# A change to a kernel

A Trainium2 kernel in Tile for eight cores. Each change is traced through the code before it is run; then its result is given, and at the end why.

## The inputs

From the reference program:

~~~python
D_MODEL = 1024
BATCH = 1
SEQ = 2048
DEPTH = 1
N_META = 16
SWA_HEADS = 8
SWA_KV_HEADS = 2
SWA_HEAD_DIM = 64
SWA_WIDTH = SWA_HEADS * SWA_HEAD_DIM
SWA_KV_WIDTH = SWA_KV_HEADS * SWA_HEAD_DIM
WINDOW = 128
GLA_HEADS = 4
GLA_WIDTH = D_MODEL - SWA_WIDTH
GLA_V_DIM = GLA_WIDTH // GLA_HEADS
GLA_K_DIM = GLA_V_DIM // 2
GLA_K_WIDTH = GLA_HEADS * GLA_K_DIM
GLA_GATE_RANK = 16
GLA_TAU = 16.0
GLA_CHUNK = 64
D_FF = ((8 * D_MODEL + 3 * 256 - 1) // (3 * 256)) * 256
LN_EPS = 1e-5
RMS_EPS = 1e-6
ALPHA = (2.0 * DEPTH) ** 0.25
BETA = (8.0 * DEPTH) ** -0.25
IN_SPLITS = (SWA_WIDTH, SWA_KV_WIDTH, SWA_KV_WIDTH,
             GLA_K_WIDTH, GLA_K_WIDTH, GLA_WIDTH,
             GLA_WIDTH, GLA_GATE_RANK)
D_IN = int(sum(IN_SPLITS))
NEG_INF = -1e30
kernel_name = "hymba_gla_swa_sink_alibi_deepnorm"
_drawn_inputs = setup_float32
def setup_float32(seed: int = 0) -> dict:
    key = jax.random.key(0)
    ks = jax.random.split(key, 20)
    f32 = jnp.float32
    nrm = lambda k, shape, s: jax.random.normal(k, shape, dtype=f32) * s
    col_scale = np.ones((D_IN,), dtype=np.float32)
    off = np.concatenate([[0], np.cumsum(IN_SPLITS)])
    col_scale[off[2]:off[3]] = BETA
    col_scale[off[5]:off[6]] = BETA
    return {
        "x": nrm(ks[0], (BATCH, SEQ, D_MODEL), 1.0),
        "meta_tokens": nrm(ks[1], (N_META, D_MODEL), 1.0),
        "ln_in_g": 1.0 + nrm(ks[2], (D_MODEL,), 0.02),
        "ln_in_b": nrm(ks[3], (D_MODEL,), 0.02),
        "w_in": nrm(ks[4], (DEPTH, D_MODEL, D_IN), D_MODEL ** -0.5) * jnp.asarray(col_scale),
        "b_in": nrm(ks[5], (DEPTH, D_IN), 0.02),
        "w_gate_lr2": nrm(ks[6], (DEPTH, GLA_GATE_RANK, GLA_K_WIDTH), GLA_GATE_RANK ** -0.5),
        "b_gate_lr2": nrm(ks[7], (DEPTH, GLA_K_WIDTH), 0.1),
        "attn_sinks": nrm(ks[8], (DEPTH, SWA_HEADS), 0.5),
        "gla_norm_g": 1.0 + nrm(ks[9], (DEPTH, GLA_V_DIM), 0.02),
        "w_out": nrm(ks[10], (DEPTH, D_MODEL, D_MODEL), BETA * D_MODEL ** -0.5),
        "ln1_g": 1.0 + nrm(ks[11], (DEPTH, D_MODEL), 0.02),
        "ln1_b": nrm(ks[12], (DEPTH, D_MODEL), 0.02),
        "w_ffn_gate": nrm(ks[13], (DEPTH, D_MODEL, D_FF), D_MODEL ** -0.5),
        "w_ffn_up": nrm(ks[14], (DEPTH, D_MODEL, D_FF), D_MODEL ** -0.5),
        "w_ffn_down": nrm(ks[15], (DEPTH, D_FF, D_MODEL), BETA * D_FF ** -0.5),
        "ln2_g": 1.0 + nrm(ks[16], (DEPTH, D_MODEL), 0.02),
        "ln2_b": nrm(ks[17], (DEPTH, D_MODEL), 0.02),
    }
def setup_float32(seed=0):
    import zlib
    import numpy as np
    out = dict(_drawn_inputs(seed))
    spreads = {}
    factors = {'meta_tokens': 3.889,
     'b_in': 4.463,
     'b_gate_lr2': 5.816,
     'attn_sinks': 8.0,
     'gla_norm_g': 8.0,
     'ln1_g': 2.723,
     'ln1_b': 2.767,
     'ln2_g': 2.86,
     'ln2_b': 2.874}
    for name, (base, spread) in spreads.items():
        noise = np.random.default_rng([zlib.crc32(name.encode()), seed]).standard_normal(out[name].shape)
        drawn = base * np.exp(spread * noise) if base else spread * noise
        out[name] = __import__('jax').numpy.asarray(drawn.astype(out[name].dtype))
    for name, factor in factors.items():
        out[name] = (out[name] * factor).astype(out[name].dtype)
    return out
def setup_inputs():
    return {k: jnp.asarray(v).astype(jnp.bfloat16) for k, v in setup_float32(0).items()}
~~~

## The kernel

This version passes the check below. Parts that the changes do not touch are left out, as marked.

~~~python
import numpy as np
import concourse.bass as bass
import concourse.tile as tile
from concourse import mybir
from concourse.libnrt import PhysicalAddress, get_dma_mask_from_physical, logical_to_physical_core_id
FP32 = mybir.dt.float32
BF16 = mybir.dt.bfloat16
AF = mybir.ActivationFunctionType
ALU = mybir.AluOpType
AX = mybir.AxisListType
ALPHA = 2.0 ** 0.25
LN_EPS = 1e-5
RMS_EPS = 1e-6
TAU = 16.0
# ... lines 15 to 17 left out
def kernel(tc, ins, outs):
# ... lines 19 to 21 left out
    b_in = ins["b_in"]
# ... lines 23 to 30 left out
    with ExitStack() as st:
        const = st.enter_context(tc.sbuf_pool(name="const", bufs=1))
# ... lines 33 to 39 left out
        h1T = const.tile([128, 8, 256], BF16, name="h1T")
        mix = st.enter_context(ExitStack())
        act = mix.enter_context(tc.sbuf_pool(name="act", bufs=1))
        wk = mix.enter_context(tc.sbuf_pool(name="wk", bufs=2))
        def mm_ps(name="mm"):
            return ps.tile([128, 512], FP32, name=name, tag="mm", bufs=6)
        def tp_ps(name="tp"):
            return ps.tile([128, 1024], BF16, name=name, tag="tp", bufs=2)
        ACTF = nc.scalar.activation
        man = ExitStack()
        man.enter_context(tc.manual_schedule(engines={ET.PE, ET.Activation, ET.DVE, ET.Pool}))
        every = act.tile([128, 8, 260], BF16, name="every")
        ccs = ExitStack()
        cc1 = ccs.enter_context(tc.collective(replica_groups=GROUPS, shared_outs=[every[:]], sems=1))
        warm = const.tile([128, 1], FP32, name="warm")
        nc.vector.memset(warm[:], 0.0)
        wz = const.tile([128, 512], BF16, name="wz")
        nc.vector.memset(wz[:], 0.0)
# ... lines 58 to 63 stand in the diff
        nc.vector.memset(neghalf[:], -0.5)
        vs = act.tile([128, 3, 2, 65], BF16, name="vs")
        nc.vector.memset(vs[:], 1.0)
        ad = [act.tile([128, 2, 2, 128], BF16, name=f"ad{hh}") for hh in range(2)]
        for hh in range(2):
            nc.vector.memset(ad[hh][64:128, :, :, 0:64], 0.0)
        sbd = act.tile([128, 2, 2, 128], BF16, name="sbd")
# ... lines 71 to 76 left out
        xm = act.tile([16, 1024], BF16, name="xm")
        xh = act.tile([128, 1024], BF16, name="xh")
# ... lines 79 to 82 left out
        nc.sync.dma_start(out=xh[:], in_=x[0, bass.ds(halo_off, 128), :])
        tab = const.tile([128, 16], FP32, name="tab")
        nc.sync.dma_start(out=tab[:], in_=table_d[bass.ds(pid, 1), :].to_broadcast([128, 16]))
        def rows(t, r0, n, src, eng=None):
            (eng or nc.scalar).dma_start(out=t[r0:r0 + n, :], in_=src.rearrange("(a p) -> a p", p=128))
        nc.scalar.dma_start(out=xm[:], in_=ins["meta_tokens"][:, :])
        rows(vra, 0, 8, ins["ln_in_g"][:])
# ... lines 90 to 95 stand in the diff
        def load_wi(a, b):
            nc.sync.dma_start(out=wi[:, :, a:b], in_=w_in_v[:, :, a:b])
# ... lines 98 to 110 stand in the diff
        nc.sync.dma_start(out=wo[:], in_=w_out.rearrange("(k p) c -> p k c", p=128))
        wgu = []
        wgu_src = [ins[nm][0].rearrange("(k p) f -> p k f", p=128) for nm in ("w_ffn_gate", "w_ffn_up")]
        def load_gu(c, t):
# ... lines 115 to 118 left out
        def gu_tile(name="wgu"):
            return wts.tile([128, 2, 8, 256], BF16, name=name, tag="wgu", bufs=4)
        for c in range(4):
            load_gu(c, gu_tile())
        g2 = const.tile([128, 1024], BF16, name="g2")
        b2 = const.tile([128, 1024], BF16, name="b2")
        nc.sync.dma_start(out=g2[:], in_=ins["ln2_g"][0:1, :].to_broadcast([128, 1024]))
        nc.sync.dma_start(out=b2[:], in_=ins["ln2_b"][0:1, :].to_broadcast([128, 1024]))
# ... lines 127 to 136 stand in the diff
        meta_o = (128, 0)
        for blk in range(2):
            p0, p1 = prev_c[blk]
            nc.gpsimd.iota(dist[:, blk, p0:p1], pattern=[[-1, 128]], base=128, channel_multiplier=1,
                           allow_small_or_imprecise_dtypes=True)
            nc.gpsimd.affine_select(out=dist[:, blk, p0:p1], in_=dist[:, blk, p0:p1], compare_op=ALU.is_gt,
                                    fill=1e30, base=0, pattern=[[1, 128]], channel_multiplier=-1)
# ... lines 144 to 146 left out
            nc.gpsimd.affine_select(out=dist[:, blk, c0:c1], in_=dist[:, blk, c0:c1], compare_op=ALU.is_ge,
                                    fill=1e30, base=0, pattern=[[-1, 128]], channel_multiplier=1)
# ... lines 149 to 152 left out
        bias = const.tile([128, 2, 8, 274], FP32, name="bias")
        def bias_mul(h, eng):
            if eng == 0:
                nc.vector.tensor_scalar(out=bias[:, :, h, :], in0=dist[:], scalar1=-(2.0 ** -(h + 1)), scalar2=None, op0=ALU.mult)
            else:
                nc.scalar.mul(out=bias[:, :, h, :], in_=dist[:], mul=-(2.0 ** -(h + 1)))
# ... lines 159 to 166 stand in the diff
        def pow_rs(rs, n=1):
            nc.gpsimd.tensor_tensor(out=rs, in0=rs, in1=neghalf[0:rs.shape[0], 0:n], op=ALU.pow)
        def ln_stats_dve(srcs, p, eps):
            stt = wk.tile([128, 2, 6], FP32, name="stt", tag="stt", bufs=4)
            for jj in range(2):
                nc.vector.bn_stats(out=stt[0:p, jj, :], in_=srcs[jj])
            mv = wk.tile([128, 2], FP32, name="mv", tag="mv", bufs=4)
            nc.vector.bn_aggr(out=mv[0:p, :], in_=stt[0:p].rearrange("p a b -> p (a b)"))
            rs = wk.tile([128, 1], FP32, name="rs", tag="rs", bufs=4)
            nc.vector.tensor_scalar(out=rs[0:p], in0=mv[0:p, 1:2], scalar1=eps, scalar2=None, op0=ALU.add)
            pow_rs(rs[0:p])
            return mv, rs
        pts = [act.tile([128, 274, 8], BF16, name=f"pt{b}") for b in range(2)]
        junk_v = pts[1][:].rearrange("p k h -> p (k h)")[:, 0:1024]
        def sums_act(src, p):
            mv = wk.tile([128, 2], FP32, name="mva", tag="mva", bufs=3)
            ACTF(out=junk_v[0:p], in_=src, func=AF.Identity, scale=1.0 / 1024, accum_out=mv[0:p, 0:1])
            ACTF(out=junk_v[0:p], in_=src, func=AF.Square, scale=1.0 / 32, accum_out=mv[0:p, 1:2])
            return mv
        def sums_fin(mv, p, eps):
            sq = wk.tile([128, 1], FP32, name="sq", tag="sq", bufs=3)
            nc.vector.tensor_tensor(out=sq[0:p], in0=mv[0:p, 0:1], in1=mv[0:p, 0:1], op=ALU.mult)
            rs = wk.tile([128, 1], FP32, name="rsa", tag="rsa", bufs=3)
            nc.vector.scalar_tensor_tensor(out=rs[0:p], in0=mv[0:p, 1:2], scalar=eps, in1=sq[0:p], op0=ALU.add, op1=ALU.subtract)
            pow_rs(rs[0:p])
            return rs
        def ln_apply(src, p, mv, rs):
            nc.vector.tensor_scalar(out=src, in0=src, scalar1=mv[0:p, 0:1], scalar2=rs[0:p, :],
                                    op0=ALU.subtract, op1=ALU.mult)
        def evac_affine(eng, out_ap, in_ap, g_ap, b_ap):
            if eng == 0:
                nc.vector.tensor_scalar(out=out_ap, in0=in_ap, scalar1=g_ap, scalar2=b_ap,
                                        op0=ALU.mult, op1=ALU.add)
            else:
                ACTF(out=out_ap, in_=in_ap, func=AF.Identity, bias=b_ap, scale=g_ap)
# ... lines 202 to 242 stand in the diff
            p = mm_ps()
            n = r1 - r0
            for k in KO:
                nc.tensor.matmul(p[0:m, 0:n], lhsT=wi[:, k, cols:cols + m], rhs=hT[:, k, r0:r1],
                                 start=(k == 0), stop=(k == 7))
# ... lines 248 to 257 stand in the diff
            if eng == 0:
                nc.vector.tensor_scalar(out=qT[:, t, :], in0=p[:, 0:256], scalar1=col(V_Q + t), scalar2=0.125,
                                        op0=ALU.add, op1=ALU.mult)
            else:
                ACTF(out=qT[:, t, :], in_=p[:, 0:256], func=AF.Identity, scale=0.125, bias=vce[:, t:t + 1])
        q_proj(0, 1)
        q_proj(1, 0)
        tpx = [tp_ps("tp_aux").rearrange("p (k c) -> p k c", k=4) for _ in range(2)]
        for k in range(8):
            nc.tensor.transpose(tpx[k // 4][:, k % 4, 128:144], xm[:, k * 128:(k + 1) * 128], ident[0:16, 0:16])
        for k in range(8):
            nc.tensor.transpose(tpx[k // 4][:, k % 4, 0:128], xh[:, k * 128:(k + 1) * 128], ident[:])
        for k in KO:
# ... lines 271 to 277 stand in the diff
        nc.gpsimd.tensor_scalar(out=nslp[:], in0=nsl[:], scalar1=tab[:, 0:1], scalar2=None, op0=ALU.mult)
        halo_m = const.tile([128, 1], FP32, name="halo_m")
        nc.gpsimd.tensor_scalar(out=halo_m[:], in0=tab[:, 1:2], scalar1=-1.0, scalar2=None, op0=ALU.mult)
        def bias_fix(h0, h1):
            nc.vector.tensor_scalar(out=bias[:, 0, h0:h1, 0:128], in0=bias[:, 0, h0:h1, 0:128],
                                    scalar1=halo_m[:], scalar2=None, op0=ALU.add)
            for blk in range(2):
                m0 = meta_o[blk]
                nc.gpsimd.tensor_tensor(out=bias[:, blk, h0:h1, m0:m0 + 16], in0=bias[:, blk, h0:h1, m0:m0 + 16],
                                        in1=nslp[:, h0:h1].unsqueeze(2).to_broadcast([128, h1 - h0, 16]), op=ALU.add)
                nc.gpsimd.tensor_copy(out=bias[:, blk, h0:h1, m0 + 16:m0 + 17], in_=sk[:, h0:h1].unsqueeze(2))
        bias_fix(0, 4)
        for h in (5, 6, 7):
            nc.gpsimd.tensor_scalar(out=bias[:, :, h, :], in0=dist[:], scalar1=-(2.0 ** -(h + 1)), scalar2=None, op0=ALU.mult)
        p = projT(2304, 128, 402, m=16)
        glT = act.tile([16, 274], BF16, name="glT")
        nc.vector.tensor_scalar(out=glT[:], in0=p[0:16, 0:274], scalar1=col(V_GL, 0, 16), scalar2=None, op0=ALU.add)
        kT = act.tile([128, 2, 402], BF16, name="kT")
        p = projT(512, 0, 402)
# ... lines 297 to 301 left out
        cs = act.tile([128, 2, 274], FP32, name="cs")
        for ct in range(2):
# ... lines 304 to 318 left out
        b128 = act.tile([128, 2, 2], FP32, name="b128")
        for par in range(2):
# ... lines 321 to 323 left out
        dms = []
        for ct in range(2):
# ... lines 326 to 330 left out
            dm = wk.tile([128, 4, 64], FP32, name="dm", tag="dm")
            nc.gpsimd.tensor_tensor(out=dm[:], in0=bc, in1=rf[:].to_broadcast([128, 4, 64]), op=ALU.subtract)
            nc.gpsimd.tensor_scalar(out=dm[:], in0=dm[:], scalar1=85.0 * TAU, scalar2=-85.0 * TAU, op0=ALU.min, op1=ALU.max)
            d1 = wk.tile([128, 2, 2, 64], FP32, name="d1", tag="d1")
# ... lines 335 to 339 left out
        def score(blk, h):
            kc = (0, 128)[blk]
            jq, par, g = h // 2, h % 2, h // 4
# ... lines 343 to 350 left out
        def scores(blk, g):
            for h in range(4 * g, 4 * g + 4):
                score(blk, h)
        at = {}
        def at_m(blk):
            m0 = meta_o[blk]
            tpm = tp_ps("tpm")
            nc.tensor.transpose(tpm[:, 0:128], pts[blk][:, m0:m0 + 16, :].rearrange("p k h -> p (k h)"), ident[:])
            ptm = wk.tile([128, 128], BF16, name="ptm", tag="ptm")
            ACTF(out=ptm[:], in_=tpm[:, 0:128], func=AF.Copy)
            at[blk, "m"] = ptm
            at[blk, "o"] = wk.tile([128, 512], BF16, name="osb", tag="osb")
        def chunks(blk):
            return (((0, 128), 0), ((146, 274), 1)) if blk == 0 else (((18, 146), 1), ((146, 274), 2))
        def at_t(blk, g):
            P = pts[blk]
            tpa = tp_ps("tpa")
            for ci, ((c0, c1), _) in enumerate(chunks(blk)):
                for t in range(4):
                    nc.tensor.transpose(tpa[:, ci * 512 + t * 128:ci * 512 + (t + 1) * 128], P[:, c0:c1, g * 4 + t], ident[:])
            pta = wk.tile([128, 2, 512], BF16, name="pta", tag="pta", bufs=2)
            if g == 0:
                nc.vector.tensor_copy(out=pta[:].rearrange("p a b -> p (a b)"), in_=tpa[:])
            else:
                nc.scalar.copy(out=pta[:].rearrange("p a b -> p (a b)"), in_=tpa[:])
            at[blk, g] = pta
        def at_v(blk, g):
            pta, ptm, osb, P, m0 = at[blk, g], at[blk, "m"], at[blk, "o"], pts[blk], meta_o[blk]
            o_ps = mm_ps("o_ps")
            for t in range(4):
                for ci in range(2):
                    nc.tensor.matmul(o_ps[:, t * 65:(t + 1) * 65], lhsT=pta[:, ci, t * 128:(t + 1) * 128],
                                     rhs=vs[:, chunks(blk)[ci][1], g, :], start=(t == 0 and ci == 0), stop=False, skip_group_check=True)
            nc.tensor.matmul(o_ps[:, 0:260], lhsT=ptm[:], rhs=vbd[:, g * 4:(g + 1) * 4, :].rearrange("p h d -> p (h d)"),
                             start=False, stop=True, skip_group_check=True)
            ov = o_ps[:, 0:260].rearrange("p (t d) -> p t d", t=4)
            den = wk.tile([128, 4, 1], FP32, name="den", tag="den")
            nc.vector.tensor_tensor(out=den[:], in0=ov[:, :, 64:65], in1=P[:, m0 + 16, g * 4:(g + 1) * 4].unsqueeze(2), op=ALU.add)
            nc.vector.reciprocal(out=den[:], in_=den[:])
            nc.vector.tensor_tensor(out=osb[:, g * 256:(g + 1) * 256].rearrange("p (t d) -> p t d", t=4), in0=ov[:, :, 0:64],
                                    in1=den[:].to_broadcast([128, 4, 64]), op=ALU.mult)
        def at_o(blk):
            osb = at[blk, "o"]
            tpo = tp_ps("tpo")
            for t in range(4):
                nc.tensor.transpose(tpo[:, t * 128:(t + 1) * 128], osb[:, t * 128:(t + 1) * 128], ident[:])
            ACTF(out=oT[:, 0:4, blk * 128:(blk + 1) * 128], in_=tpo[:, 0:512].rearrange("p (t q) -> p t q", t=4),
                 func=AF.Copy, scale=1.0 / ALPHA)
# ... lines 399 to 401 left out
        for ct in range(2):
# ... lines 403 to 407 left out
        nc.gpsimd.tensor_tensor(out=snd[:, 258:260].unsqueeze(2), in0=btot[:, :, 0:1], in1=snd[:, 256:258].unsqueeze(2), op=ALU.subtract)
        scores(0, 0)
        kgT = act.tile([128, 2, 274], BF16, name="kgT")
        for ct in range(2):
            p = projT(1024 + ct * 128, 128, 402)
            if ct == 0:
# ... lines 414 to 419 stand in the diff
            nc.vector.tensor_tensor(out=ks[:, ct, 18:274], in0=kgT[:, ct, 18:274], in1=e[:, 18:274], op=ALU.mult)
        q_proj(2, 0)
# ... lines 422 to 429 stand in the diff
            nc.vector.tensor_tensor(out=vg[:, tt, :], in0=p[:], in1=bb[:, 128:640], op=ALU.add)
        kst = act.tile([128, 2, 256], BF16, name="kst")
        kstm = act.tile([16, 256], BF16, name="kstm")
        tp = tp_ps("tp_ks")
        for tt in range(2):
# ... lines 435 to 437 left out
        for ct in range(2):
            nc.tensor.transpose(tp[0:16, 512 + ct * 128:512 + (ct + 1) * 128], ks[:, ct, 0:16], ident[:])
        nc.vector.tensor_copy(out=kst[:].rearrange("p a b -> p (a b)"), in_=tp[:, 0:512])
        nc.scalar.copy(out=kstm[:], in_=tp[0:16, 512:768])
# ... lines 442 to 453 left out
        for ct in range(2):
# ... lines 455 to 461 left out
        inc1 = cc1.remote_dma_broadcast_einops(every[:], snd[:], remote_sem=cc1.sems[0], repeat="R p f -> S p R f")
        cc1.wait_inc(cc1.sems[0], inc1, acquire=[every[:]])
        ccs.close()
        vgm = act.tile([16, 512], BF16, name="vgm")
        tp = tp_ps("tp_vm")
        for jx in range(4):
            nc.tensor.transpose(tp[0:16, jx * 128:(jx + 1) * 128], vmT[:, jx, :], ident[:])
        nc.tensor.transpose(tp[:, 512:640], vrT[:].rearrange("p k h -> p (k h)"), ident[:])
        nc.scalar.copy(out=vgm[:], in_=tp[0:16, 0:512])
        nc.vector.tensor_tensor(out=vbd[:, :, 0:64].rearrange("p (g t) d -> p g t d", g=2),
# ... lines 472 to 550 stand in the diff
            pv = p[:].rearrange("p (tt ct i) -> p tt ct i", tt=2, ct=2)
            for tt in range(2):
                o = tt * 128
                for ct in range(2):
                    nc.tensor.matmul(pv[0:64, tt, ct, 0:64], lhsT=km[hs, ct, o:o + 64], rhs=qm[hs, ct, o:o + 64], start=True, stop=True)
                    nc.tensor.matmul(pv[64:128, tt, ct, 64:128], lhsT=km[hs, ct, o + 64:o + 128], rhs=qm[hs, ct, o + 64:o + 128], start=True, stop=True)
                    nc.tensor.matmul(pv[0:64, tt, ct, 64:128], lhsT=x1[hs, ct, o:o + 64], rhs=x1[hs, ct, o + 64:o + 128], start=True, stop=True)
# ... lines 558 to 566 stand in the diff
            for ct in range(2):
                nc.tensor.matmul(p[:, ct * 128:(ct + 1) * 128], lhsT=x2[hs, ct, 0:128], rhs=x2[hs, ct, 128:256], start=True, stop=True)
# ... lines 569 to 601 stand in the diff
            for half in range(2):
                for j in range(4):
                    nc.tensor.matmul(pp[half][:, j * 128:(j + 1) * 128], lhsT=hT[:, half * 4 + j, own(tt)],
                                     rhs=ident[:], start=(j == 0), stop=False, skip_group_check=True)
# ... lines 606 to 612 left out
        def og_mm(tt):
# ... lines 614 to 623 left out
            for ct in range(2):
                nc.tensor.matmul(o_ps[:, ct * 256:(ct + 1) * 256], lhsT=qi[:, ct, tt * 128:(tt + 1) * 128],
                                 rhs=sbd[:, ct].rearrange("p h d -> p (h d)"), start=False, stop=True, skip_group_check=True)
        def og_norm(tt):
            o_ps = ogs[tt]
            p0f = pts[0][:].rearrange("p k h -> p (k h)")
            sq = p0f[:, 1024:2048].bitcast(FP32).rearrange("p (h d) -> p h d", h=4)
            ACTF(out=sq.rearrange("p h d -> p (h d)"), in_=o_ps[:], func=AF.Square, scale=128.0 ** -0.5)
# ... lines 632 to 639 stand in the diff
                nc.vector.scalar_tensor_tensor(out=og[:, hs], in0=o_ps[:, hs], scalar=rs4[:, h:h + 1], in1=sr[:, tt, hs],
                                               op0=ALU.mult, op1=ALU.mult)
            ogs[tt] = og
        def og_t(tt):
            og = ogs[tt]
            tp = tp_ps("tp_og")
# ... lines 646 to 652 stand in the diff
            stt = wk.tile([128, 2, 6], FP32, name="stt", tag="stt", bufs=4)
            for jj in range(2):
                nc.vector.bn_stats(out=stt[:, jj, :], in_=pp[jj][:])
            mv = wk.tile([128, 2], FP32, name="mv", tag="mv", bufs=4)
# ... lines 657 to 664 stand in the diff
            nc.vector.tensor_scalar(out=xn[:, 0:512], in0=pp[0][:], scalar1=mv[:, 0:1], scalar2=rs[:],
                                    op0=ALU.subtract, op1=ALU.mult)
            ACTF(out=xn[:, 512:1024], in_=pp[1][:], func=AF.Identity, bias=nmr[:], scale=rs[:])
        def ln1_b(tt):
            xn = xo[:, tt, :]
            tps = [tp_ps("tp_h1") for _ in range(2)]
# ... lines 671 to 675 left out
        def gate_up(f, c0, c1):
# ... lines 677 to 679 left out
            pu = mm_ps("pu")
            for gi, p in enumerate((pg, pu)):
                for k in KO:
                    nc.tensor.matmul(p[:, 0:n], lhsT=t[:, gi, k, jf * 128:(jf + 1) * 128], rhs=h1T[:, k, c0:c1],
                                     start=(k == 0), stop=(k == 7))
            sg = sgp.tile([128, 256], BF16, name="sg", tag="sg", bufs=3)
# ... lines 686 to 709 stand in the diff
        for f in range(SPLIT):
            gate_up(f, 0, 128)
            if f == 0:
                ln1_a(1)
            if f == 2:
                ln1_b(1)
# ... lines 716 to 719 left out
        act = st.enter_context(tc.sbuf_pool(name="ffn", bufs=1, reuse_waits="tile"))
        wk = st.enter_context(tc.sbuf_pool(name="wkf", bufs=2, reuse_waits="tile"))
# ... lines 722 to 733 left out
        with tc.collective(replica_groups=GROUPS, shared_outs=[evs[:]], sems=3) as cc:
            piece = 0
            for tt in range(2):
# ... lines 737 to 755 left out
                rs = wk.tile([128, 1], FP32, name="rs", tag="rs")
# ... lines 757 to 760 left out
                for half in range(2):
                    hs = slice(half * 512, (half + 1) * 512)
# ... lines 763 to 773 left out
                    for arm in tc.SwitchCoreId([mybir.EngineType.Pool, mybir.EngineType.SP], n=256):
                        rank = arm.logical % 8
                        base = arm.logical - rank
# ... lines 777 to 790 left out
~~~

## The check

Each version is built for the chip and then run in the instruction-level simulator with its race detector on. The run must end, and the outputs must be finite and agree with the reference within bounds. A version can fail by a data race, a semaphore race, a deadlock, NaN or inf, wrong values, a read of memory that it has not written, or a refusal by the build. The simulator fills memory that was never written with NaN and refuses most reads of bytes that still belong to an earlier tile. Tile gives a tile its slot at its first write; tiles of one tag take their slots in the order in which the code first writes them, while other ready work may be reordered; a deadlock over slots is found when the kernel is built. The race detector takes semaphore waits and drains, with what follows from them, as order. Queue order serves between TensorE's matmuls and transposes, except in the row-tile case below; on another engine it does not order a compute instruction's write after an earlier compute instruction's read, whatever the distance. It also counts as data races, when nothing orders them, two engines on one PSUM bank and 32-partition quadrant, reads included; two matmuls from different row tiles of one tiling mode into one bank and quadrant; and two Pool instructions in which different Q7 cores both read or both write the same 16 partitions, the cores being counted from each operand's start partition. A wait on an engine's compute instruction covers its earlier compute instructions. Most reads of SBUF or PSUM bytes last written under another tensor's name are refused, padding included.

## Change 1, to the kernel above

~~~diff
--- before.py
+++ after.py
@@ -58,6 +58,7 @@
         vra = const.tile([34, 128], BF16, name="vra")
         vrb = const.tile([32, 128], BF16, name="vrb")
         nc.vector.memset(vrb[:], 0.0)
+        vrc = const.tile([17, 128], BF16, name="vrc")
         hT = act.tile([128, 8, 402], BF16, name="hT")
         nc.vector.memset(hT[:, :, 144:146], 0.0)
         neghalf = const.tile([128, 4], FP32, name="neghalf")
@@ -90,6 +91,16 @@
         rows(vra, 8, 8, ins["ln_in_b"][:])
         rows(vra, 16, 18, b_in[0, 0:2304])
         ACTF(out=warm[:], in_=warm[:], func=AF.Softplus)
+        ident = const.tile([128, 128], BF16, name="ident")
+        nc.gpsimd.memset(ident[:], 0.0)
+        nc.gpsimd.affine_select(out=ident[:], in_=ident[:], compare_op=ALU.not_equal, fill=1.0,
+                                base=0, pattern=[[-1, 128]], channel_multiplier=1)
+        wg2 = const.tile([16, 256], BF16, name="wg2")
+        sk = const.tile([128, 8], BF16, name="sk")
+        nc.gpsimd.dma_start(out=vrb[0:1, 0:16], in_=b_in[0:1, 2304:2320])
+        nc.gpsimd.dma_start(out=wg2[:], in_=ins["w_gate_lr2"][0])
+        rows(vrb, 1, 2, ins["b_gate_lr2"][0, :], nc.gpsimd)
+        nc.gpsimd.dma_start(out=sk[:], in_=ins["attn_sinks"][0:1, :].to_broadcast([128, 8]))
         w_in = ins["w_in"]
         wi = wts.tile([128, 8, 2320], BF16, name="wi", tag="wi")
         w_in_v = w_in[0].rearrange("(k p) e -> p k e", p=128)
@@ -98,13 +109,12 @@
         load_wi(0, 256)
         load_wi(2304, 2320)
         load_wi(512, 768)
-        load_wi(1024, 1280)
+        load_wi(768, 1280)
         bb = const.tile([128, 1152], BF16, name="bb")
         nc.sync.dma_start(out=bb[:, 0:128], in_=b_in[0:1, 640:768].to_broadcast([128, 128]))
         load_wi(256, 512)
         load_wi(1280, 1792)
         nc.sync.dma_start(out=bb[:, 128:1152], in_=b_in[0:1, 1280:2304].to_broadcast([128, 1024]))
-        load_wi(768, 1024)
         load_wi(1792, 2304)
         wo = wts.tile([128, 8, 1024], BF16, name="wo")
         w_out = ins["w_out"][0]
@@ -127,10 +137,6 @@
         wgm = wts.tile([128, 4, 2, 8, 256], BF16, name="wgm", tag="wi")
         for c in range(4):
             load_gu(4 + c, wgm[:, c])
-        ident = const.tile([128, 128], BF16, name="ident")
-        nc.gpsimd.memset(ident[:], 0.0)
-        nc.gpsimd.affine_select(out=ident[:], in_=ident[:], compare_op=ALU.not_equal, fill=1.0,
-                                base=0, pattern=[[-1, 128]], channel_multiplier=1)
         dist = const.tile([128, 2, 274], FP32, name="dist")
         prev_c = ((0, 128), (18, 146))
         cur_c = ((146, 274), (146, 274))
@@ -159,8 +165,10 @@
         wps = mm_ps("wps")
         for i in range(18):
             nc.tensor.matmul(wps[:], lhsT=wz[:, 0:128], rhs=wz[:], start=True, stop=True)
-        V_LG, V_LB, V_Q, V_K, V_VS, V_QG, V_KG, V_VG, V_1G, V_1B, V_BG, V_GN, V_GL = 0, 8, 16, 20, 21, 22, 24, 26, 34, 42, 50, 52, 53
+        V_LG, V_LB, V_Q, V_K, V_VS, V_QG, V_KG, V_VG, V_GL, V_BG, V_GN, V_1G, V_1B = 0, 8, 16, 20, 21, 22, 24, 26, 34, 35, 37, 38, 46
         vca = const.tile([128, 34], FP32, name="vca")
+        vce = const.tile([128, 6], FP32, name="vce")
+        vcg = const.tile([128, 2], FP32, name="vcg")
         vcb = const.tile([128, 20], FP32, name="vcb")
         def col(i, p0=0, p1=128, n=1):
             return vca[p0:p1, i:i + n] if i < 34 else vcb[p0:p1, i - 34:i - 34 + n]
@@ -202,41 +210,34 @@
         xs = [xo[:, t, :] for t in range(2)]
         mask8 = const.tile([128, 8], FP32, name="mask8")
         nc.vector.tensor_reduce(out=mask8[:], in_=ident[:].rearrange("p (k h) -> p h k", h=8), axis=AX.X, op=ALU.add)
-        mv_m = sums_act(xm[:], 16)
+        lnm = ln_stats_dve([xm[:, 0:512], xm[:, 512:1024]], 16, LN_EPS)
         bias_mul(3, 1)
         ln0 = ln_stats_dve([xs[0][:, 0:512], xs[0][:, 512:1024]], 128, LN_EPS)
         mv_1 = sums_act(xs[1], 128)
-        mv_h = sums_act(xh[:], 128)
         bias_mul(4, 1)
-        rs_m = sums_fin(mv_m, 16, LN_EPS)
-        bias_mul(0, 0)
-        rs_1 = sums_fin(mv_1, 128, LN_EPS)
-        ln_apply(xs[0], 128, *ln0)
+        ln_apply(xm[:], 16, *lnm)
         vca_ps = ps.tile([128, 1024], BF16, name="vca_ps", tag="mm", bufs=6)
         nc.tensor.transpose(vca_ps[:, 0:34], vra[:], ident[0:34, 0:34])
         nc.vector.tensor_copy(out=vca[:], in_=vca_ps[:, 0:34])
+        ln_apply(xs[0], 128, *ln0)
         tpo_ = [tp_ps("tp_own").rearrange("p (k c) -> p k c", k=4) for _ in range(2)]
         def tpose_own(t):
             for k in range(8):
                 nc.tensor.transpose(tpo_[k // 4][:, k % 4, t * 128:(t + 1) * 128], xs[t][:, k * 128:(k + 1) * 128], ident[:])
         tpose_own(0)
-        rs_h = sums_fin(mv_h, 128, LN_EPS)
+        rs_1 = sums_fin(mv_1, 128, LN_EPS)
+        lnh = ln_stats_dve([xh[:, 0:512], xh[:, 512:1024]], 128, LN_EPS)
         ln_apply(xs[1], 128, mv_1, rs_1)
         tpose_own(1)
-        ln_apply(xm[:], 16, mv_m, rs_m)
-        ln_apply(xh[:], 128, mv_h, rs_h)
+        rows(vrc, 0, 1, ins["gla_norm_g"][0, :], nc.gpsimd)
+        rows(vrc, 1, 8, ins["ln1_g"][0, :], nc.gpsimd)
+        rows(vrc, 9, 8, ins["ln1_b"][0, :], nc.gpsimd)
+        nc.vector.tensor_scalar(out=vce[:], in0=vca[:, 16:22], scalar1=0.125, scalar2=None, op0=ALU.mult)
+        nc.vector.tensor_scalar(out=vcg[:], in0=vca[:, V_QG:V_QG + 2], scalar1=0.125, scalar2=None, op0=ALU.mult)
         KO = (0, 4, 1, 5, 2, 6, 3, 7)
         for k in KO:
             evac_affine(k // 4, hT[:, k, 146:402], tpo_[k // 4][:, k % 4, :], col(V_LG + k), col(V_LB + k))
-        wg2 = const.tile([16, 256], BF16, name="wg2")
-        sk = const.tile([128, 8], BF16, name="sk")
-        nc.gpsimd.dma_start(out=vrb[19:20, 0:16], in_=b_in[0:1, 2304:2320])
-        nc.gpsimd.dma_start(out=wg2[:], in_=ins["w_gate_lr2"][0])
-        rows(vrb, 16, 2, ins["b_gate_lr2"][0, :], nc.gpsimd)
-        rows(vrb, 18, 1, ins["gla_norm_g"][0, :], nc.gpsimd)
-        rows(vrb, 0, 8, ins["ln1_g"][0, :], nc.gpsimd)
-        rows(vrb, 8, 8, ins["ln1_b"][0, :], nc.gpsimd)
-        nc.gpsimd.dma_start(out=sk[:], in_=ins["attn_sinks"][0:1, :].to_broadcast([128, 8]))
+        ln_apply(xh[:], 128, *lnh)
         bias_mul(1, 0)
         bias_mul(2, 0)
         def projT(cols, r0, r1, m=128):
@@ -248,10 +249,6 @@
             return p
         def own(tt):
             return slice(146 + tt * 128, 146 + (tt + 1) * 128)
-        vce = const.tile([128, 6], FP32, name="vce")
-        nc.vector.tensor_scalar(out=vce[:], in0=vca[:, 16:22], scalar1=0.125, scalar2=None, op0=ALU.mult)
-        vcg = const.tile([128, 2], FP32, name="vcg")
-        nc.vector.tensor_scalar(out=vcg[:], in0=vca[:, V_QG:V_QG + 2], scalar1=0.125, scalar2=None, op0=ALU.mult)
         qT = act.tile([128, 4, 256], BF16, name="qT")
         def q_proj(t, eng):
             p = projT(t * 128, 146, 402)
@@ -271,7 +268,7 @@
             evac_affine(k // 4, hT[:, k, 0:144], tpx[k // 4][:, k % 4, 0:144], col(V_LG + k), col(V_LB + k))
         vcb_ps = tp_ps("vcb_ps")
         nc.tensor.transpose(vcb_ps[:, 0:32], vrb[:], ident[0:32, 0:32])
-        nc.vector.tensor_copy(out=vcb[:], in_=vcb_ps[:, 0:20])
+        nc.vector.tensor_copy(out=vcb[:, 0:3], in_=vcb_ps[:, 0:3])
         nbg = act.tile([128, 2], FP32, name="nbg")
         nc.vector.tensor_scalar(out=nbg[:], in0=col(V_BG, n=2), scalar1=-1.0, scalar2=None, op0=ALU.mult)
         nslp = const.tile([128, 8], FP32, name="nslp")
@@ -414,6 +411,16 @@
                 ACTF(out=kgT[:, ct, :], in_=p[:, 0:274], func=AF.Identity, bias=col(V_KG + ct))
             else:
                 nc.vector.tensor_scalar(out=kgT[:, ct, :], in0=p[:, 0:274], scalar1=col(V_KG + ct), scalar2=None, op0=ALU.add)
+        qgT = act.tile([128, 2, 256], BF16, name="qgT")
+        def qg_proj(ct, eng):
+            p = projT(768 + ct * 128, 146, 402)
+            if eng == 0:
+                nc.vector.tensor_scalar(out=qgT[:, ct, :], in0=p[:, 0:256], scalar1=col(V_QG + ct), scalar2=0.125,
+                                        op0=ALU.add, op1=ALU.mult)
+            else:
+                ACTF(out=qgT[:, ct, :], in_=p[:, 0:256], func=AF.Identity, scale=0.125, bias=vcg[:, ct:ct + 1])
+        qg_proj(0, 1)
+        qg_proj(1, 0)
         for ct in range(2):
             e = es[ct]
             nc.vector.tensor_tensor(out=ks[:, ct, 0:16], in0=kgT[:, ct, 0:16], in1=e[:, 0:16], op=ALU.mult)
@@ -422,8 +429,48 @@
         q_proj(3, 1)
         bias_fix(4, 8)
         scores(0, 1)
+        qi = act.tile([128, 2, 256], BF16, name="qi")
+        qm = act.tile([128, 2, 256], BF16, name="qm")
+        km = act.tile([128, 2, 256], BF16, name="km")
+        x1 = act.tile([128, 2, 256], BF16, name="x1")
+        x2 = act.tile([128, 2, 256], BF16, name="x2")
+        def decays(ct):
+            b = cs[:, ct, 18:274]
+            kk = kgT[:, ct, 18:274]
+            dm, d1 = dms[ct]
+            dmf = dm[:].rearrange("p c t -> p (c t)")
+            e1 = wk.tile([128, 256], BF16, name="e1", tag="e1")
+            ACTF(out=e1[:], in_=dmf, func=AF.Exp, scale=-1.0 / TAU)
+            nc.vector.tensor_tensor(out=qm[:, ct, :], in0=qgT[:, ct, :], in1=e1[:], op=ALU.mult)
+            e2 = wk.tile([128, 256], BF16, name="e2", tag="e2")
+            ACTF(out=e2[:], in_=dmf, func=AF.Exp, scale=1.0 / TAU)
+            nc.vector.tensor_tensor(out=km[:, ct, :], in0=kk, in1=e2[:], op=ALU.mult)
+            e3 = wk.tile([128, 256], BF16, name="e3", tag="e3")
+            e3v = e3[:].rearrange("p (h c t) -> p h c t", h=2, c=2)
+            for par in range(2):
+                ACTF(out=e3v[:, :, par, :], in_=d1[:, :, par, :], func=AF.Exp, scale=(1 - 2 * par) / TAU)
+            for par, src in ((0, kk), (1, qgT[:, ct, :])):
+                v = lambda a: a.rearrange("p (h c t) -> p h c t", h=2, c=2)[:, :, par, :]
+                nc.vector.tensor_tensor(out=v(x1[:, ct, :]), in0=v(src), in1=v(e3[:]), op=ALU.mult)
+            e4 = wk.tile([128, 256], BF16, name="e4", tag="e4")
+            for par in range(2):
+                sl = slice(par * 128, (par + 1) * 128)
+                ACTF(out=e4[:, sl], in_=b[:, sl], func=AF.Exp, scale=(1 - 2 * par) / TAU, bias=b128[:, ct, par:par + 1])
+            nc.vector.tensor_tensor(out=x2[:, ct, 0:128], in0=kk[:, 0:128], in1=e4[:, 0:128], op=ALU.mult)
+            nc.vector.tensor_tensor(out=x2[:, ct, 128:256], in0=qgT[:, ct, 128:256], in1=e4[:, 128:256], op=ALU.mult)
+            e = wk.tile([128, 256], BF16, name="ei", tag="ei")
+            ACTF(out=e[:], in_=b, func=AF.Exp, scale=-1.0 / TAU)
+            nc.gpsimd.tensor_tensor(out=qi[:, ct, :], in0=qgT[:, ct, :], in1=e[:], op=ALU.mult)
+        vcc_ps = tp_ps("vcc_ps")
+        nc.tensor.transpose(vcc_ps[:, 0:17], vrc[:], ident[0:17, 0:17])
+        nc.vector.tensor_copy(out=vcb[:, 3:20], in_=vcc_ps[:, 0:17])
+        causal = const.tile([128, 128], FP32, name="causal")
+        nc.gpsimd.memset(causal[:], 1.0)
+        nc.gpsimd.affine_select(out=causal[:], in_=causal[:], compare_op=ALU.is_ge, fill=0.0,
+                                base=0, pattern=[[1, 128]], channel_multiplier=-1)
         vg = act.tile([128, 2, 512], BF16, name="vg")
         for tt in range(2):
+            decays(tt)
             p = mm_ps()
             for k in range(8):
                 nc.tensor.matmul(p[:], lhsT=hT[:, k, own(tt)], rhs=wi[:, k, 1280:1792], start=(k == 0), stop=(k == 7))
@@ -472,79 +519,23 @@
                                 in0=tp[:, 512:640].rearrange("p (g d) -> p g d", g=2).unsqueeze(2).to_broadcast([128, 2, 4, 64]),
                                 in1=mask8[:].rearrange("p (g t) -> p g t", g=2).unsqueeze(3).to_broadcast([128, 2, 4, 64]), op=ALU.mult)
         nc.gpsimd.tensor_copy(out=vbd[:, :, 64:65], in_=mask8[:].unsqueeze(2))
-        qgT = act.tile([128, 2, 256], BF16, name="qgT")
-        def qg_proj(ct, eng):
-            p = projT(768 + ct * 128, 146, 402)
-            if eng == 0:
-                nc.vector.tensor_scalar(out=qgT[:, ct, :], in0=p[:, 0:256], scalar1=col(V_QG + ct), scalar2=0.125,
-                                        op0=ALU.add, op1=ALU.mult)
-            else:
-                ACTF(out=qgT[:, ct, :], in_=p[:, 0:256], func=AF.Identity, scale=0.125, bias=vcg[:, ct:ct + 1])
         rg = act.tile([128, 2, 512], BF16, name="rg")
         def rg_proj(tt):
             p = mm_ps()
             for k in range(8):
                 nc.tensor.matmul(p[:], lhsT=hT[:, k, own(tt)], rhs=wi[:, k, 1792:2304], start=(k == 0), stop=(k == 7))
             nc.vector.tensor_tensor(out=rg[:, tt, :], in0=p[:], in1=bb[:, 640:1152], op=ALU.add)
-        at_m(0)
-        at_t(0, 0)
-        qg_proj(0, 1)
-        at_t(0, 1)
-        qg_proj(1, 0)
-        sm_ps = mm_ps("sm_ps")
-        for ct in range(2):
-            for hh in range(2):
-                h = 2 * ct + hh
-                nc.tensor.matmul(sm_ps[hh * 64:(hh + 1) * 64, ct * 128:(ct + 1) * 128],
-                                 lhsT=kstm[:, ct * 128 + hh * 64:ct * 128 + (hh + 1) * 64],
-                                 rhs=vgm[:, h * 128:(h + 1) * 128], start=True, stop=True)
+        a2 = []
         smeta = act.tile([128, 256], BF16, name="smeta")
-        nc.scalar.copy(out=smeta[:], in_=sm_ps[:, 0:256])
-        at_v(0, 0)
-        at_v(0, 1)
-        rg_proj(0)
-        qi = act.tile([128, 2, 256], BF16, name="qi")
-        qm = act.tile([128, 2, 256], BF16, name="qm")
-        km = act.tile([128, 2, 256], BF16, name="km")
-        x1 = act.tile([128, 2, 256], BF16, name="x1")
-        x2 = act.tile([128, 2, 256], BF16, name="x2")
-        def decays(ct):
-            b = cs[:, ct, 18:274]
-            kk = kgT[:, ct, 18:274]
-            dm, d1 = dms[ct]
-            dmf = dm[:].rearrange("p c t -> p (c t)")
-            e1 = wk.tile([128, 256], BF16, name="e1", tag="e1")
-            ACTF(out=e1[:], in_=dmf, func=AF.Exp, scale=-1.0 / TAU)
-            nc.vector.tensor_tensor(out=qm[:, ct, :], in0=qgT[:, ct, :], in1=e1[:], op=ALU.mult)
-            e2 = wk.tile([128, 256], BF16, name="e2", tag="e2")
-            ACTF(out=e2[:], in_=dmf, func=AF.Exp, scale=1.0 / TAU)
-            nc.vector.tensor_tensor(out=km[:, ct, :], in0=kk, in1=e2[:], op=ALU.mult)
-            e3 = wk.tile([128, 256], BF16, name="e3", tag="e3")
-            e3v = e3[:].rearrange("p (h c t) -> p h c t", h=2, c=2)
-            for par in range(2):
-                ACTF(out=e3v[:, :, par, :], in_=d1[:, :, par, :], func=AF.Exp, scale=(1 - 2 * par) / TAU)
-            for par, src in ((0, kk), (1, qgT[:, ct, :])):
-                v = lambda a: a.rearrange("p (h c t) -> p h c t", h=2, c=2)[:, :, par, :]
-                nc.vector.tensor_tensor(out=v(x1[:, ct, :]), in0=v(src), in1=v(e3[:]), op=ALU.mult)
-            e4 = wk.tile([128, 256], BF16, name="e4", tag="e4")
-            for par in range(2):
-                sl = slice(par * 128, (par + 1) * 128)
-                ACTF(out=e4[:, sl], in_=b[:, sl], func=AF.Exp, scale=(1 - 2 * par) / TAU, bias=b128[:, ct, par:par + 1])
-            nc.vector.tensor_tensor(out=x2[:, ct, 0:128], in0=kk[:, 0:128], in1=e4[:, 0:128], op=ALU.mult)
-            nc.vector.tensor_tensor(out=x2[:, ct, 128:256], in0=qgT[:, ct, 128:256], in1=e4[:, 128:256], op=ALU.mult)
-            e = wk.tile([128, 256], BF16, name="ei", tag="ei")
-            ACTF(out=e[:], in_=b, func=AF.Exp, scale=-1.0 / TAU)
-            nc.gpsimd.tensor_tensor(out=qi[:, ct, :], in0=qgT[:, ct, :], in1=e[:], op=ALU.mult)
-        causal = const.tile([128, 128], FP32, name="causal")
-        nc.gpsimd.memset(causal[:], 1.0)
-        nc.gpsimd.affine_select(out=causal[:], in_=causal[:], compare_op=ALU.is_ge, fill=0.0,
-                                base=0, pattern=[[1, 128]], channel_multiplier=-1)
-        decays(0)
-        at_o(0)
-        decays(1)
-        scores(1, 0)
-        rg_proj(1)
-        a2 = []
+        def smeta_f():
+            sm_ps = mm_ps("sm_ps")
+            for ct in range(2):
+                for hh in range(2):
+                    h = 2 * ct + hh
+                    nc.tensor.matmul(sm_ps[hh * 64:(hh + 1) * 64, ct * 128:(ct + 1) * 128],
+                                     lhsT=kstm[:, ct * 128 + hh * 64:ct * 128 + (hh + 1) * 64],
+                                     rhs=vgm[:, h * 128:(h + 1) * 128], start=True, stop=True)
+            nc.scalar.copy(out=smeta[:], in_=sm_ps[:, 0:256])
         def intra(hh):
             hs = slice(hh * 64, (hh + 1) * 64)
             p = mm_ps()
@@ -558,9 +549,15 @@
             a = ad[hh]
             pf = p[:].rearrange("p (s i) -> p s i", s=4)
             af = a[:].rearrange("p tt ct i -> p (tt ct) i")
-            nc.vector.tensor_tensor(out=af[0:64], in0=pf[0:64], in1=causal[0:64, :].unsqueeze(1).to_broadcast([64, 4, 128]), op=ALU.mult)
-            nc.vector.tensor_tensor(out=af[64:128, :, 64:128], in0=pf[64:128, :, 64:128],
-                                    in1=causal[64:128, 64:128].unsqueeze(1).to_broadcast([64, 4, 64]), op=ALU.mult)
+            if hh == 0:
+                nc.vector.tensor_tensor(out=af[0:64], in0=pf[0:64], in1=causal[0:64, :].unsqueeze(1).to_broadcast([64, 4, 128]), op=ALU.mult)
+                nc.vector.tensor_tensor(out=af[64:128, :, 64:128], in0=pf[64:128, :, 64:128],
+                                        in1=causal[64:128, 64:128].unsqueeze(1).to_broadcast([64, 4, 64]), op=ALU.mult)
+            else:
+                nc.scalar.copy(out=af[0:64], in_=pf[0:64])
+                nc.scalar.copy(out=af[64:128, :, 64:128], in_=pf[64:128, :, 64:128])
+                nc.gpsimd.affine_select(out=af, in_=af, compare_op=ALU.is_ge, fill=0.0, base=0,
+                                        pattern=[[0, 4], [1, 128]], channel_multiplier=-1)
         def cross(hh):
             hs = slice(hh * 64, (hh + 1) * 64)
             p = mm_ps()
@@ -569,33 +566,42 @@
             a = act.tile([128, 2, 128], BF16, name=f"a2{hh}")
             nc.scalar.copy(out=a[:].rearrange("p c i -> p (c i)"), in_=p[:, 0:256])
             a2.append(a)
-        for hh in range(2):
-            intra(hh)
-        for hh in range(2):
-            cross(hh)
         bm = act.tile([128, 2, 8], FP32, name="bm")
         wgt = act.tile([128, 2, 9], FP32, name="wgt")
-        pcs = []
-        for ct in range(2):
-            nc.vector.tensor_tensor(out=bm[:, ct, :], in0=every[:, :, 256 + ct], in1=every[:, :, 258 + ct], op=ALU.add)
-            nc.vector.tensor_tensor(out=bm[:, ct, :], in0=bm[:, ct, :], in1=tab[:, 2:10], op=ALU.mult)
-            pc = wk.tile([128, 8], FP32, name="pc", tag="pc")
-            nc.vector.tensor_tensor_scan(out=pc[:], data0=bm[:, ct, :], data1=bm[:, ct, :], initial=0.0, op0=ALU.add, op1=ALU.bypass)
-            ACTF(out=wgt[:, ct, 0:8], in_=pc[:], func=AF.Exp, scale=-1.0, bias=pc[:, 7:8])
-            ACTF(out=wgt[:, ct, 8:9], in_=pc[:, 7:8], func=AF.Exp)
-        for ct in range(2):
-            nc.vector.tensor_tensor(out=wgt[:, ct, 0:8], in0=wgt[:, ct, 0:8], in1=tab[:, 2:10], op=ALU.mult)
-        si_ps = mm_ps("si_ps")
-        dgs = {}
-        for ct in range(2):
-            for r in (0, 1, 2, 3, 4, 5, 6, 8):
-                dg = wk.tile([128, 128], BF16, name="dg", tag="dg", bufs=6)
-                nc.vector.tensor_scalar(out=dg[:], in0=ident[:], scalar1=wgt[:, ct, r:r + 1], scalar2=None, op0=ALU.mult)
-                src = every[:, r, ct * 128:(ct + 1) * 128] if r < 8 else smeta[:, ct * 128:(ct + 1) * 128]
-                nc.tensor.matmul(si_ps[:, ct * 128:(ct + 1) * 128], lhsT=dg[:], rhs=src, start=(r == 0), stop=(r == 8))
-        for hh in range(2):
-            hs = slice(hh * 64, (hh + 1) * 64)
-            nc.vector.tensor_copy(out=sbd[hs, :, hh, :], in_=si_ps[hs, 0:256].rearrange("p (c d) -> p c d", c=2))
+        def prefix():
+            for ct in range(2):
+                nc.vector.tensor_tensor(out=bm[:, ct, :], in0=every[:, :, 256 + ct], in1=every[:, :, 258 + ct], op=ALU.add)
+            nc.vector.tensor_tensor(out=bm[:], in0=bm[:], in1=tab[:, 2:10].unsqueeze(1).to_broadcast([128, 2, 8]), op=ALU.mult)
+            pcs = []
+            for ct in range(2):
+                pc = wk.tile([128, 8], FP32, name="pc", tag="pc")
+                nc.vector.tensor_tensor_scan(out=pc[:], data0=bm[:, ct, :], data1=bm[:, ct, :], initial=0.0, op0=ALU.add, op1=ALU.bypass)
+                ACTF(out=wgt[:, ct, 0:8], in_=pc[:], func=AF.Exp, scale=-1.0, bias=pc[:, 7:8])
+                ACTF(out=wgt[:, ct, 8:9], in_=pc[:, 7:8], func=AF.Exp)
+            for ct in range(2):
+                nc.vector.tensor_tensor(out=wgt[:, ct, 0:8], in0=wgt[:, ct, 0:8], in1=tab[:, 2:10], op=ALU.mult)
+            si_ps = mm_ps("si_ps")
+            dgs = {}
+            RR = (0, 1, 2, 3, 4, 5, 6, 8)
+            for r in RR:
+                for ct in range(2):
+                    dg = dgs[ct, r] = wk.tile([128, 128], BF16, name="dg", tag="dg", bufs=6)
+                    if ct == 0:
+                        nc.vector.tensor_scalar(out=dg[:], in0=ident[:], scalar1=wgt[:, ct, r:r + 1], scalar2=None, op0=ALU.mult)
+                    else:
+                        ACTF(out=dg[:], in_=ident[:], func=AF.Copy, scale=wgt[:, ct, r:r + 1])
+                    src = every[:, r, ct * 128:(ct + 1) * 128] if r < 8 else smeta[:, ct * 128:(ct + 1) * 128]
+                    nc.tensor.matmul(si_ps[:, ct * 128:(ct + 1) * 128], lhsT=dg[:], rhs=src,
+                                     start=(r == 0 and ct == 0), stop=(r == 8), skip_group_check=True)
+            for hh in range(2):
+                hs = slice(hh * 64, (hh + 1) * 64)
+                nc.vector.tensor_copy(out=sbd[hs, :, hh, :], in_=si_ps[hs, 0:256].rearrange("p (c d) -> p c d", c=2))
+        sr = act.tile([128, 2, 512], BF16, name="sr")
+        th = h1T[:, 0:4, :].rearrange("p (t a) c -> p t (a c)", t=2)
+        def silu_r(tt):
+            ACTF(out=th[:, tt, :], in_=rg[:, tt, :], func=AF.Tanh, scale=0.5)
+            nc.gpsimd.tensor_tensor(out=th[:, tt, :], in0=th[:, tt, :], in1=rg[:, tt, :], op=ALU.mult)
+            nc.gpsimd.tensor_tensor(out=sr[:, tt, :], in0=th[:, tt, :], in1=rg[:, tt, :], op=ALU.add)
         ops = {}
         def op_a(tt):
             pp = ops[tt] = [mm_ps("op") for _ in range(2)]
@@ -632,8 +638,7 @@
             rs4 = wk.tile([128, 4], FP32, name="rs4", tag="rs4")
             nc.vector.tensor_reduce(out=rs4[:], in_=sq, axis=AX.X, op=ALU.add)
             nc.vector.tensor_scalar(out=rs4[:], in0=rs4[:], scalar1=RMS_EPS, scalar2=None, op0=ALU.add)
-            ACTF(out=rs4[:], in_=rs4[:], func=AF.Sqrt)
-            nc.vector.reciprocal(out=rs4[:], in_=rs4[:])
+            pow_rs(rs4[:], 4)
             og = p0f[:, tt * 512:(tt + 1) * 512]
             for h in range(4):
                 hs = slice(h * 128, (h + 1) * 128)
@@ -646,7 +651,7 @@
             for h in range(4):
                 nc.tensor.transpose(tp[:, h * 128:(h + 1) * 128], og[:, h * 128:(h + 1) * 128], ident[:])
             nc.vector.tensor_scalar(out=oT[:, 4:8, tt * 128:(tt + 1) * 128], in0=tp[:, 0:512].rearrange("p (h q) -> p h q", h=4),
-                                    scalar1=col(V_GN), scalar2=1.0 / ALPHA, op0=ALU.mult, op1=ALU.mult)
+                                    scalar1=col(V_GN), scalar2=0.5 / ALPHA, op0=ALU.mult, op1=ALU.mult)
         xns = {}
         def ln1_a(tt):
             pp = ops[tt]
@@ -657,8 +662,7 @@
             nc.vector.bn_aggr(out=mv[:], in_=stt[:].rearrange("p a b -> p (a b)"))
             rs = wk.tile([128, 1], FP32, name="rs", tag="rs", bufs=4)
             nc.vector.tensor_scalar(out=rs[:], in0=mv[:, 1:2], scalar1=LN_EPS / ALPHA ** 2, scalar2=None, op0=ALU.add)
-            ACTF(out=rs[:], in_=rs[:], func=AF.Sqrt)
-            nc.vector.reciprocal(out=rs[:], in_=rs[:])
+            pow_rs(rs[:])
             xn = xo[:, tt, :]
             nmr = wk.tile([128, 1], FP32, name="nmr", tag="nmr")
             nc.vector.scalar_tensor_tensor(out=nmr[:], in0=mv[:, 0:1], scalar=-1.0, in1=rs[:], op0=ALU.mult, op1=ALU.mult)
@@ -686,24 +690,39 @@
             ACTF(out=sg[:, 0:n], in_=pg[:, 0:n], func=AF.Silu)
             nc.vector.scalar_tensor_tensor(out=aTs[f][:, c0:c1], in0=pu[:, 0:n], scalar=1.0 / ALPHA, in1=sg[:, 0:n],
                                            op0=ALU.mult, op1=ALU.mult)
+        for hh in range(2):
+            intra(hh)
+        for hh in range(2):
+            cross(hh)
+        at_m(0)
+        at_t(0, 0)
+        rg_proj(0)
+        at_t(0, 1)
+        smeta_f()
+        scores(1, 0)
+        at_v(0, 0)
+        at_v(0, 1)
+        silu_r(0)
+        rg_proj(1)
+        at_o(0)
         scores(1, 1)
-        sr = act.tile([128, 2, 512], BF16, name="sr")
-        ACTF(out=sr[:].rearrange("p a b -> p (a b)"), in_=rg[:].rearrange("p a b -> p (a b)"), func=AF.Silu)
+        prefix()
+        silu_r(1)
         og_mm(0)
+        og_norm(0)
         og_mm(1)
         op_a(0)
-        og_norm(0)
         at_m(1)
         at_t(1, 0)
+        at_t(1, 1)
         og_t(0)
-        at_t(1, 1)
+        og_norm(1)
         op_k(0, range(4, 8))
         at_v(1, 0)
+        at_v(1, 1)
         ln1_a(0)
-        at_v(1, 1)
-        og_norm(1)
+        og_t(1)
         at_o(1)
-        og_t(1)
         op_a(1)
         ln1_b(0)
         op_k(1, range(4, 8))
~~~

### Trace

1. The hunks in order.
 - 58: new const tile `vrc` [17,128].
 - 90: `ident`, `wg2`, `sk` and the gpsimd loads into `vrb` rows 0 to 2 move up.
 - 98: `load_wi(768, 1280)` replaces two loads.
 - 127: the old `ident` block goes.
 - 159: the V_ indices are renumbered; `vce` and `vcg` are allocated.
 - 202: layer-norm statistics for xm and xh move from ACT to DVE; `bias_mul(0, 0)` and two `sums_fin` calls disappear; `vrc` loads are added.
 - 248: the old `vce`/`vcg` lines go.
 - 271: the `vcb` copy is narrowed to 0:3.
 - 414, 422: `qg_proj`, `decays`, the `vcc_ps` transpose and `causal` move up.
 - 472 to 569: `smeta_f`, `prefix`, `silu_r` become functions; `intra(1)` uses ACT and Pool; one start flag is left in `si_ps`.
 - 632, 646, 657: `pow_rs` replaces Sqrt and reciprocal; the gate factor becomes 0.5.
 - 686: a new call order.

2. Do the new column indices match the rows?
 - `vrb` row 0 is the gate-rank bias, rows 1 and 2 are `b_gate_lr2`. After the transpose, `vcb[:, 0:3]` takes columns 0 to 2.
 - V_GL=34 gives 34-34=0, and V_BG=35 gives 1 and 2.
 - `vrc` row 0 is `gla_norm_g`, rows 1 to 8 are ln1_g, rows 9 to 16 are ln1_b. They land in `vcb[:, 3:20]`, 17 columns.
 - V_GN=37 gives 3, V_1G=38 gives 4 to 11, V_1B=46 gives 12 to 19.
 - `vrb` is zeroed by memset before its partial rows, so the 32-row transpose reads written bytes. All 17 rows of `vrc`, of 128 elements each, are filled by DMAs. The mapping is consistent.

3. Does the merged load cover its readers? `wi[:, :, 768:1280]` covers the qg columns 768 to 1023 and the kg columns 1024 to 1279, and stands before both projections. The columns are covered.

4. The hunk at 202 removes `bias_mul`. Which heads of `bias` are still written?
 - `bias` is [128,2,8,274], with one slice per head from `bias_mul(h, eng)` or from the Pool loop.
 - Before the change, the calls were `bias_mul(3, 1)`, `bias_mul(4, 1)`, `bias_mul(0, 0)`, `bias_mul(1, 0)`, `bias_mul(2, 0)` and the Pool loop `for h in (5, 6, 7)`. These are eight heads, each once.
 - After the change: 3 and 4 on ACT, 1 and 2 on DVE, 5, 6 and 7 on Pool. Seven heads remain.
 - Is head 0 re-added elsewhere? The header `+210,34` matches 34 printed new lines of the hunk, and no added line in any hunk contains `bias_mul(0` or another full write of `bias[:, :, 0, :]`.
 - Could an omitted line write it? The omitted lines are unchanged, and the old code wrote head 0 at the removed line, before its first printed reader, so no unseen writer is to be assumed.

5. Who reads head 0 first?
 - `bias_fix(0, 4)` runs `nc.vector.tensor_scalar(out=bias[:, 0, h0:h1, 0:128], in0=bias[:, 0, h0:h1, 0:128], ...)` with h0=0 and h1=4. It reads `bias[:, 0, 0, 0:128]`, 128 FP32 per partition, in place.
 - The Pool add with `m0 = meta_o[blk]` reads, for blk 0, `bias[:, 0, 0, 128:144]`, and for blk 1 `bias[:, 1, 0, 0:16]`.
 - The sink copies write only columns 144 and 16. Nothing before wrote the other bytes.
 - The tile has its slot from the writes to other heads, so these are unwritten bytes of a live tile. They hold the NaN fill, and the add of `halo_m` keeps NaN. `scores(0, 0)` runs head 0 next, though the body of `score` is left out. The read is certain on every schedule.

6. Can a build refusal or a slot deadlock come before that?
 - Tag `tp` has 2 slots. `tpo_` takes both, is evacuated by the `hT[:, k, 146:402]` loop, then `tpx` takes both, then `vcb_ps`. Each earlier reader stands before the next writer in code.
 - Tag `mm` has 6. At the tail, `og_mm(0)`, `og_mm(1)` and the two tiles of `op_a(0)` make 4. `at_v` takes further ones that its DVE ops release. By `op_a(1)`, `ln1_a(0)` and both `og_norm` calls have read theirs.
 - `stt`, `mv`, `rs` have 4 slots against three early users (lnm, ln0, lnh).
 - `dg` has 6 slots, and each matmul follows its own writer, so release goes in order. No cycle shows.

7. Is `si_ps` right with one start flag? Its start at r=0, ct=0 clears the bank's bits. The first ct=1 write then finds clear bits and overwrites, since groups use disjoint columns; the Trainium skill's PSUM page gives exactly this idiom. The matmuls are full-array, so queue order serves.

8. Does `intra(1)` mask correctly? ACT copies `af[0:64]` and the lower-right blocks. The corner `ad[hh][64:128, :, :, 0:64]` holds the memset zeros. The Pool `affine_select` keeps i - p >= 0 over [128,4,128], in SBUF, so Pool is legal there. The result equals the causal product.

9. Does `silu_r` keep the scale? tanh(r/2)·r + r = 2·r·sigmoid(r), and `scalar2=0.5 / ALPHA` halves it. `th` lies in `h1T`, which `ln1_b` fills only later under the same name; `silu_r(1)` precedes it. `pow_rs(rs4[:], 4)` uses `neghalf[..., 0:4]`, a [128,4] tile. These hold.

10. Are the moved `decays` fed? They need `qgT`, `kgT`, `cs`, `dms`, `b128`, all written by printed earlier code. `vcg` is written from `vca` before `qg_proj(0, 1)`. These close.

11. Weighing. One fault is certain: head 0 of `bias` has lost its only full write, and `bias_fix(0, 4)` reads it early, before scores and any output. The expected first failure is a read of memory never written. NaN spreading onward is the same fault seen later. No other place traced fails.

Verdict before the run: it reads memory that it has not written, or goes out of bounds (chance of passing: 3 in 100).

### Result

The version read memory that it had not written, or went out of bounds.

~~~text
concourse.bass_interp.WorkerFailure: Worker process crashed during simulation: 1 (exit code 1), 2 (exit code 1), 3 (exit code 1), 4 (exit code 1), 5 (exit code 1), 6 (exit code 1), 7 (exit code 1), 8 (exit code 1)
Worker 1 raised RuntimeError: Attempt to read data for sbuf tensor bias_234 (id: 39) accessed memory that's partially uninitialized
(The other workers' errors are in this exception's `raised`, and on stderr.)
~~~

## Trying a fix

Steps 4 and 5 found this fault: worker 1's message names `bias_234`, the tile `bias`, partially uninitialized because the hunk at 202 dropped `bias_mul(0, 0)`. A repair must write head 0 on both blocks before `bias_fix(0, 4)`; beside its DVE siblings it keeps the new statistics order.

~~~diff
--- before.py
+++ after.py
@@ -239,4 +239,5 @@
             evac_affine(k // 4, hT[:, k, 146:402], tpo_[k // 4][:, k % 4, :], col(V_LG + k), col(V_LB + k))
         ln_apply(xh[:], 128, *lnh)
+        bias_mul(0, 0)
         bias_mul(1, 0)
         bias_mul(2, 0)
~~~

The restored call writes all 274 columns of both blocks for head 0, so heads 0 to 7 each have one full write before their first reader. It allocates no tile. Its only input is `dist`, which the next DVE call, `bias_mul(1, 0)`, already needs, so no new engine cycle arises. The remaining risk is a fault later in the reordered code, such as the moved `decays`, that the early read hid. Chance of passing: 84 in 100.

The patched version passed the check.

The run confirms that the missing write of head 0 was the fault and that it hid no other that this check finds; the patched version was not run on a chip. The patch cures it: head 0 gets its values back from the DVE multiply that the kernel had before, again ahead of the q projections. The call could also stand directly before `bias_fix(0, 4)`. The check tested the other hunks together, so none is proven alone.

## Why change 1 failed

The deciding rule is the check's: a version fails by a read of memory that it has not written. It goes by bytes, so the writes to the other heads of the tile do not cover head 0. Before the change, the DVE call between the two `sums_fin` calls of `rs_m` and `rs_1` protected the in-place reads.

On a chip (not run) head 0 would take whatever bytes lay there, plus corrections, instead of -0.5 times `dist`; the code settles that the ALiBi term is missing, so the chip is harmed too.

The trace in hindsight. The forecast was right, and step 4 decided it by counting the heads, with step 5 naming the first reader.

Step 1's count of two lost `sums_fin` calls is right: those of `rs_m` and `rs_h` go, and that of `rs_1` only moves lower. One slip in step 1 is that it lists the `vcc_ps` transpose among the parts that move up; it is new, as the old code took all 20 columns of `vcb` from `vcb_ps`. No finding depends on it.

Step 10 is wrong to say that printed code writes everything the moved `decays` needs. The writes of `cs` and `b128` and the filling of `dms` stand in left-out lines; only those of `qgT` and `kgT` are printed. That these inputs are fed in time is borne out by the patched run alone.

Step 4 assumed that no left-out line writes head 0, which the result bears out. Steps 6 to 10 name no second fault; the patched version keeps those lines, and the check accepts them there.

To carry over. When a change reshuffles per-slice initialising calls of one tile, list for each read, in place or not, the slices written before it, and confirm that they cover every byte of the read range.
